# A change to a kernel

A Trainium2 kernel in Tile for eight cores. Each change is traced through the code before it is run; then its result is given, and at the end why.

## The inputs

From the reference program:

~~~python
D_MODEL = 1024
BATCH = 1
SEQ = 256
DEPTH = 1
DEC_BATCH = 1
DEC_SEQ = 512
PAST_LEN = 128
D_MIX = D_MODEL
MLA_HEADS = 8
MLA_NOPE = 64
MLA_ROPE = 32
MLA_V = 64
Q_RANK = 256
KV_RANK = 128
DIFF_HEADS = 4
DIFF_HEAD_DIM = 64
DIFF_ROT = DIFF_HEAD_DIM // 4
ROPE_THETA = 500000.0
Q_BLOCK = 128
N_GROUPS = 4
EXPERTS_PER_GROUP = 8
N_EXPERTS = N_GROUPS * EXPERTS_PER_GROUP
TOP_K_IN_GROUP = 2
EXPERT_FF = 256
EPS = 1e-6
D_DIFF_QK = DIFF_HEADS * 2 * DIFF_HEAD_DIM
D_DIFF_V = DIFF_HEADS * 2 * DIFF_HEAD_DIM
SPLIT_POINTS = (Q_RANK, Q_RANK + KV_RANK, Q_RANK + KV_RANK + MLA_ROPE,
                Q_RANK + KV_RANK + MLA_ROPE + D_DIFF_QK,
                Q_RANK + KV_RANK + MLA_ROPE + 2 * D_DIFF_QK)
D_IN = Q_RANK + KV_RANK + MLA_ROPE + 2 * D_DIFF_QK + D_DIFF_V
kernel_name = "hybrid_mla_diffattn_hmoe_encoder"
~~~

The reference program's inputs, by name, type and shape, before any split over the cores:

~~~text
x_prompt: bfloat16 [1, 256, 1024]
x_sample: bfloat16 [1, 512, 1024]
attn_norm: bfloat16 [1, 1024]
w_in: bfloat16 [1, 1024, 1952]
q_norm: bfloat16 [1, 256]
w_uq: bfloat16 [1, 256, 768]
kv_norm: bfloat16 [1, 128]
w_ukv: bfloat16 [1, 128, 1024]
diff_lq1: bfloat16 [1, 64]
diff_lk1: bfloat16 [1, 64]
diff_lq2: bfloat16 [1, 64]
diff_lk2: bfloat16 [1, 64]
diff_subln: bfloat16 [1, 128]
w_out: bfloat16 [1, 1024, 1024]
ffn_norm: bfloat16 [1, 1024]
router_group: bfloat16 [1, 1024, 4]
router_group_bias: bfloat16 [1, 4]
router_expert: bfloat16 [1, 1024, 32]
router_expert_bias: bfloat16 [1, 32]
w_gate: bfloat16 [1, 32, 1024, 256]
w_up: bfloat16 [1, 32, 1024, 256]
w_down: bfloat16 [1, 32, 256, 1024]
final_norm: bfloat16 [1024]
~~~

## The kernel

This version passes the check below. Parts that the changes do not touch are left out, as marked.

~~~python
import numpy as np
import concourse.tile as tile
import concourse.bass as bass
from concourse import mybir
C8 = ("core_a", "core_b", "hbm")
BF = mybir.dt.bfloat16
F16 = mybir.dt.float16
F32 = mybir.dt.float32
F32R = mybir.dt.float32r
ACT = mybir.ActivationFunctionType
OP = mybir.AluOpType
AX = mybir.AxisListType
GROUPS = [list(range(8))]
EPS = 1e-6
SLOTS = 388
CAP = 386
I32 = mybir.dt.int32
U16 = mybir.dt.uint16
LAMBDA_INIT = 0.8 - 0.6 * float(np.exp(-0.0))
def input_shard_spec():
    return {
        "w_uq": (None, None, C8),
        "w_ukv": (None, None, C8),
    }
def _rope_tab(n, rot):
    half = rot // 2
    inv = 500000.0 ** (-np.arange(half, dtype=np.float32) / np.float32(half))
    ang = np.arange(n, dtype=np.float32)[:, None] * inv[None, :].astype(np.float32)
    c, s = np.cos(ang).astype(np.float32), np.sin(ang).astype(np.float32)
    return np.concatenate([c, c], 1), np.concatenate([-s, s], 1)
def kernel(tc, ins, outs):
    nc = tc.nc
    PE, DVE, ACTE, POOL, SP = nc.tensor, nc.vector, nc.scalar, nc.gpsimd, nc.sync
# ... lines 34 to 58 left out
    with ExitStack() as es:
# ... lines 60 to 65 left out
        def psum(tag, shape, dt=F32):
            return pp.tile(shape, dt, name=tag, tag=tag, bufs=1 if tag == "acc" else 2)
        dmy = pp.tile([128, 512], F32, name="dmy", tag="dmy", bufs=1)
        def warm(n, rhs):
            with tc.high_priority(-4000):
                for _ in range(n):
                    PE.matmul(dmy[:, 0:rhs.shape[-1]], lhsT=ones_b[:], rhs=rhs, start=True, stop=True)
        idf = cp.tile([128, 128], F32, name="idf")
        gv = cp.tile([128, 30], BF, name="gv")
# ... lines 75 to 83 left out
        wlat = wp.tile([128, 8, 416], BF, name="wlat")
        wd = wp.tile([128, 8, 256], BF, name="wdiff")
        xts = [ap.tile([128, 1024], BF, name=f"xt{i}") for i in range(6)]
        def xload(i):
            src = ins["x_prompt"][0, i * 128:(i + 1) * 128, :] if i < 2 else ins["x_sample"][0, (i - 2) * 128:(i - 1) * 128, :]
            SP.dma_start(out=xts[i][:], in_=src)
# ... lines 90 to 96 left out
        xo = ap.tile([96, 1024], BF, name="xo")
# ... lines 98 to 103 left out
        ocst = cp.tile([96, 64], F32, name="ocst")
        SP.dma_start(out=ocst[:], in_=t_ocs[bass.ds(pid * 96, 96), :])
        dcst = cp.tile([128, 6, 32], F32, name="dcst")
        SP.dma_start(out=dcst[:], in_=t_dcs[:, :].rearrange("p (i c) -> p i c", i=6))
        mcst = cp.tile([128, 2, 768], F32, name="mcst")
        SP.dma_start(out=mcst[64:96], in_=t_mcs[:, :].rearrange("p (i c) -> p i c", i=2))
        wuq = wp.tile([128, 2, 96], BF, name="wuq")
        SP.dma_start(out=wuq[:], in_=ins["w_uq"][0].rearrange("(p k) n -> p k n", k=2))
        wukv = wp.tile([128, 128], BF, name="wukv")
        SP.dma_start(out=wukv[:], in_=ins["w_ukv"][0])
        lamv = cp.tile([128, 4, 64], BF, name="lamv")
        for j, n in enumerate(["diff_lq1", "diff_lk1", "diff_lq2", "diff_lk2"]):
            SP.dma_start(out=lamv[:, j, :], in_=ins[n][0:1, :].to_broadcast([128, 64]))
        rw = wp.tile([128, 8, 36], BF, name="rw")
        SP.dma_start(out=rw[:, :, 0:4], in_=ins["router_group"][0].rearrange("(p k) n -> p k n", k=8))
        SP.dma_start(out=rw[:, :, 4:36], in_=ins["router_expert"][0].rearrange("(p k) n -> p k n", k=8))
        rb = cp.tile([96, 36], BF, name="rb")
        SP.dma_start(out=rb[:, 0:4], in_=ins["router_group_bias"][0:1, :].to_broadcast([96, 4]))
        SP.dma_start(out=rb[:, 4:36], in_=ins["router_expert_bias"][0:1, :].to_broadcast([96, 32]))
        fng = cp.tile([96, 1024], BF, name="fng")
        SP.dma_start(out=fng[:], in_=ins["final_norm"].rearrange("(o n) -> o n", o=1).to_broadcast([96, 1024]))
        wout = wp.tile([128, 8, 1024], BF, name="wout")
        for h in range(2):
            SP.dma_start(out=wout[:, 4 * (1 - h):4 * (1 - h) + 4, :], in_=ins["w_out"][0].rearrange("(k p) n -> p k n", p=128)[:, 4 * (1 - h):4 * (1 - h) + 4, :])
        wg = wp.tile([128, 4, 8, 256], BF, name="wg")
        wu = wp.tile([128, 4, 8, 256], BF, name="wu")
        wdn = wp.tile([128, 4, 2, 1024], BF, name="wdn")
        rth = cp.tile([128, 640], F16, name="rth")
        SP.dma_start(out=rth[:], in_=t_rt[:, :])
        idb = cp.tile([128, 128], BF, name="idb")
        DVE.tensor_copy(idb[:], idf[:])
        idh = cp.tile([128, 128], F16, name="idh")
        DVE.tensor_copy(idh[:], idf[:])
        ones_b = cp.tile([128, 128], BF, name="ones_b")
        POOL.memset(ones_b[:], 1.0)
        wones = cp.tile([128, 256], BF, name="wones")
        POOL.memset(wones[:], 1.0)
        wones2 = cp.tile([128, 256], BF, name="wones2")
        POOL.memset(wones2[:], 1.0)
        ones_h = cp.tile([128, 128], F16, name="ones_h")
        POOL.memset(ones_h[:], 1.0)
        ones_f = cp.tile([128, 128], F32, name="ones_f")
        POOL.memset(ones_f[:], 1.0)
        ones_r = cp.tile([128, 128], F32R, name="ones_r")
        DVE.tensor_copy(ones_r[:], ones_f[:])
        g = cp.tile([128, 28], F32, name="g")
        DVE.tensor_copy(g[:, 0:8], gv[:, 0:8])
        DVE.tensor_copy(g[:, 8:28], gv[:, 8:28])
        epst = cp.tile([128, 1], F32, name="epst")
        POOL.memset(epst[:], EPS)
        up1 = rth[:, 0:96]
        lp = cp.tile([128, 2, 64], F32, name="lp")
        DVE.tensor_tensor(lp[:], in0=lamv[:, 0::2, :], in1=lamv[:, 1::2, :], op=OP.mult)
        ls = cp.tile([128, 2], F32, name="ls")
        DVE.reduce_sum(ls[:], lp[:], axis=AX.X)
        le = cp.tile([128, 2], F32, name="le")
        ACTE.activation(le[:], ls[:], ACT.Exp)
        nlam = cp.tile([128, 1], F32, name="nlam")
        DVE.scalar_tensor_tensor(nlam[:], in0=le[:, 1:2], scalar=-LAMBDA_INIT, in1=le[:, 0:1], op0=OP.add, op1=OP.subtract)
        warm(30, wones[:])
        def rstd_of(out, ssq, n):
            np_ = out.shape[0]
            ACTE.activation(out, ssq, ACT.Ln, bias=epst[:np_, 0:1], scale=1.0 / n)
            ACTE.activation(out, out, ACT.Exp, scale=-0.5)
        junk = ap.tile([128, 1024], BF, name="junk")
        junk2 = ap.tile([128, 1024], BF, name="junk2")
        ssq = ap.tile([128, 7], F32, name="ssq")
        rst = ap.tile([128, 7], F32, name="rst")
        xoT = cp.tile([128, 8, 96], BF, name="xoT")
        def gained(xt, n, keep):
            tp = psum("st", [128, 8, n], BF)
            for k in range(8):
                PE.transpose(tp[:, k, :], xt[:n, k::8], idb[:n, :n])
            f = xp.tile([128, 8, n], F32, name="xf", tag="xf", bufs=1)
            DVE.tensor_tensor(f[:], in0=tp[:], in1=g[:, 0:8].unsqueeze(2).to_broadcast([128, 8, n]), op=OP.mult)
            ACTE.copy(keep[:], tp[:])
            hi = xp.tile([128, 8, n], BF, name="xh", tag="xh", bufs=1)
            ACTE.copy(hi[:], f[:])
            lo = xp.tile([128, 8, n], BF, name="xl", tag="xl", bufs=1)
            DVE.tensor_tensor(lo[:], in0=f[:], in1=hi[:], op=OP.subtract)
            return hi, lo
        wdh = wp.tile([128, 8, 256], BF, name="wdh")
        wdl = wp.tile([128, 8, 256], BF, name="wdl")
# ... lines 187 to 190 left out
        wdf = xp.tile([128, 2, 256], F32, name="wdf", tag="xf", bufs=1)
        POOL.tensor_tensor(wdf[:], in0=wd[:, 6:8, :], in1=g[:, 6:8].unsqueeze(2).to_broadcast([128, 2, 256]), op=OP.mult)
        POOL.tensor_tensor(wdl[:, 6:8, :], in0=wdf[:], in1=wdh[:, 6:8, :], op=OP.subtract)
        qk = ap.tile([128, 6, 128], F32, name="qk")
        vdh = ap.tile([128, 6, 128], F16, name="vdh")
        vdl = ap.tile([128, 6, 128], F16, name="vdl")
        qk4 = qk[:].rearrange("p i (c d) -> p i c d", c=2)
        r1 = ap.tile([128, 6, 2, 16], F32, name="r1")
        r2 = ap.tile([128, 6, 2, 16], F32, name="r2")
        qhl = ap.tile([128, 6, 128], F16, name="qhl")
        khh = ap.tile([128, 6, 128], F16, name="khh")
        kll = ap.tile([128, 6, 128], F16, name="kll")
        qT = ap.tile([128, 768], F16, name="qT")
        kTh = ap.tile([128, 768], F16, name="kTh")
        kTl = ap.tile([128, 768], F16, name="kTl")
        def xproj(i):
# ... lines 207 to 209 left out
            xT = xp.tile([128, 8, 128], BF, name="xT", tag="xT", bufs=3)
# ... lines 211 to 223 left out
            DVE.scalar_tensor_tensor(vdl[:, i, :], in0=pr[:, 128:256], scalar=rst[:, i:i + 1], in1=vdh[:, i, :], op0=OP.mult, op1=OP.subtract)
        def qkfinish(i0, i1):
            n = i1 - i0
            s_ = slice(i0, i1)
            def tab(lo_, hi_):
                return dcst[:, s_, lo_:hi_].unsqueeze(2).to_broadcast([128, n, 2, hi_ - lo_])
            POOL.tensor_tensor(r1[:, s_], in0=qk4[:, s_, :, 0:16], in1=tab(0, 16), op=OP.mult)
# ... lines 231 to 252 left out
        c = ap.tile([96, 512], F32, name="c")
        POOL.memset(c[:, 384:512], 0.0)
        DVE.tensor_scalar(c[:, 0:384], in0=lat[:, 0:384], scalar1=rst[:96, 6:7], scalar2=None, op0=OP.mult)
        kpe = ap.tile([96, 32], F32, name="kpe")
        DVE.tensor_scalar(kpe[:], in0=lat[:, 384:416], scalar1=rst[:96, 6:7], scalar2=None, op0=OP.mult)
        csq = ap.tile([96, 2], F32, name="csq")
        ACTE.activation(junk[:96, 0:256], c[:, 0:256], ACT.Square, accum_out=csq[:, 0:1])
        ACTE.activation(junk[:96, 256:384], c[:, 256:384], ACT.Square, accum_out=csq[:, 1:2])
        crs = ap.tile([96, 2], F32, name="crs")
# ... lines 262 to 265 left out
        kt1 = ap.tile([96, 32], F32, name="kt1")
        kt2 = ap.tile([96, 32], F32, name="kt2")
# ... lines 268 to 275 left out
        ctf = ap.tile([128, 4, 96], F32, name="ctf")
        ACTE.copy(ctf[:, 3, :], ctp[:, 3, :])
        DVE.tensor_tensor(ctf[:, 0:3, :], in0=ctp[:, 0:3, :], in1=g[:, 24:27].unsqueeze(2).to_broadcast([128, 3, 96]), op=OP.mult)
        cth = ap.tile([128, 2, 4, 96], F16, name="cth")
        ACTE.copy(cth[:, 0], ctf[:])
        DVE.tensor_tensor(cth[:, 1], in0=ctf[:], in1=cth[:, 0], op=OP.subtract)
        call = ap.tile([128, 8, 2, 4, 96], F16, name="call")
# ... lines 283 to 291 left out
        REG = [(0, 256), (256, 512)]
        def attention(nm, s_pairs, v_parts, scale, dst):
            for (c0, n) in ((256, 512), (0, 256)):
                i0, nt = c0 // 128, n // 128
                ops = psum("acc", [128, n])
                for q in range(nt):
# ... lines 298 to 301 left out
                    mx = xp.tile([128, 4], F32, name="mx" + nm, tag="mx", bufs=3)
                    DVE.tensor_reduce(mx[:, 0:1], sp[:], axis=AX.X, op=OP.max, negate=True)
                    DVE.tensor_scalar(mx[:, 1:2], in0=mx[:, 0:1], scalar1=scale, scalar2=None, op0=OP.mult)
                    P = xp.tile([128, 512], F16, name="P" + nm, tag="P", bufs=3)
# ... lines 306 to 312 left out
                    PT = xp.tile([128, 4, 128], F16, name="PT" + nm, tag="PT", bufs=3)
# ... lines 314 to 319 left out
        def gated(dma, after):
            tc.add_manual_dep(dma.ins, after.ins.name, mybir.DependencyInfo(mybir.DependencyClass.Sync, mybir.DependencyReason.DATA), reason="load after exchange")
        def alltoall(dst, src):
            with tc.collective(replica_groups=GROUPS, shared_outs=[dst[:]], sems=1) as cc:
                (recv,) = cc.sems
                inc = cc.remote_dma_broadcast_einops(dst[:], src[:], remote_sem=recv, rearrange="R p S f -> S p R f")
                cc.wait_inc(recv, inc, acquire=[dst[:]])
        ALL = slice(0, 128)
        od = ap.tile([128, 8, 96], F32, name="od")
        attention("d", [(qT, kTh, ALL), (qT, kTl, ALL)], [vdh, vdl], 0.125, od)
        ed = cp.tile([128, 8, 96], F32, name="ed")
        alltoall(ed, od)
        wrot = wp.tile([128, 2, 32], BF, name="wrot")
        DVE.tensor_scalar(wrot[:, :, 0:16], in0=wuq[:, :, 80:96], scalar1=-1.0, scalar2=None, op0=OP.mult)
        DVE.tensor_copy(wrot[:, :, 16:32], wuq[:, :, 64:80])
        wv2 = wp.tile([128, 128], BF, name="wv2")
        DVE.tensor_copy(wv2[:, 0:64], wukv[:, 64:128])
        DVE.tensor_copy(wv2[:, 64:128], wukv[:, 64:128])
        qmh = ap.tile([96, 768], F16, name="qmh")
        qml = ap.tile([96, 768], F16, name="qml")
        kmh = ap.tile([96, 768], F16, name="kmh")
        kml = ap.tile([96, 768], F16, name="kml")
        qmf = ap.tile([96, 768], F32, name="qmf")
        qt1 = ap.tile([96, 512], F32, name="qt1")
        vmh = ap.tile([128, 6, 128], F16, name="vmh")
        vml = ap.tile([128, 6, 128], F16, name="vml")
        def cat(c0):
            return (0, 32) if c0 == 0 else (32, 96)
        call_seen = None
        for (c0, n) in REG[::-1]:
# ... lines 350 to 377 left out
        ckn = ap.tile([128, 2, 768], F16, name="ckn")
# ... lines 379 to 389 left out
        om = ap.tile([128, 8, 96], F32, name="om")
        K96 = slice(0, 96)
        attention("m", [(qmh, kmh, K96), (qml, kmh, K96), (qmh, kml, K96)], [vmh, vml], float(96 ** -0.5), om)
        mxh = cp.tile([128, 8, 96], F16, name="mxh")
        mxl = cp.tile([128, 8, 96], F16, name="mxl")
        of = cp.tile([128, 4, 96], F32, name="of")
        dseen = DVE.scalar_tensor_tensor(of[:], in0=ed[:, 1::2, :], scalar=nlam[:, 0:1], in1=ed[:, 0::2, :], op0=OP.mult, op1=OP.add)
        for e in (1, 0, 2, 3):
            gated(SP.dma_start(out=wdn[:, e], in_=ins["w_down"][0, bass.ds(pid + 8 * e, 1)].rearrange("o (p k) n -> p (o k) n", k=2)), dseen)
        osq = cp.tile([128, 4, 96], F32R, name="osq")
        DVE.tensor_tensor(osq[:], in0=of[:], in1=of[:], op=OP.mult)
        oms = psum("mm", [128, 4 * 96])
        PE.matmul(oms[:], lhsT=ones_r[:], rhs=osq[:].rearrange("p h f -> p (h f)"), start=True, stop=True)
        ors = cp.tile([128, 4, 96], F32, name="ors")
        rstd_of(ors[:].rearrange("p h f -> p (h f)"), oms[:], 128)
        DVE.tensor_tensor(of[:], in0=of[:], in1=ors[:], op=OP.mult)
        sgl = cp.tile([128, 1], F32, name="sgl")
        DVE.tensor_scalar(sgl[:], in0=g[:, 27:28], scalar1=1.0 - LAMBDA_INIT, scalar2=None, op0=OP.mult)
        DVE.tensor_scalar(of[:], in0=of[:], scalar1=sgl[:, 0:1], scalar2=None, op0=OP.mult)
        ACTE.copy(mxh[:, 4:8, :], of[:])
        DVE.tensor_tensor(mxl[:, 4:8, :], in0=of[:], in1=mxh[:, 4:8, :], op=OP.subtract)
        po = [psum("tp", [128, 4, 96]) for _ in range(2)]
        def outproj(mh, kts):
            for m in range(4):
                mm = mh * 4 + m
                for t in (mxh, mxl):
                    for kt in kts:
                        PE.matmul(po[mh][:, m, :], lhsT=wout[:, kt, mm::8], rhs=t[:, kt, :], start=(m == 0 and kt == 4 and t is mxh), stop=(m == 3 and kt == 3 and t is mxl))
        outproj(0, [4, 5, 6, 7])
        outproj(1, [4, 5, 6, 7])
        em = cp.tile([128, 8, 96], F32, name="em")
        alltoall(em, om)
        es1.close()
        ap = es.enter_context(tc.sbuf_pool(name="act2", bufs=1, reuse_waits="tile"))
        for par in range(2):
            rows = slice(64 * par, 64 * par + 64)
            (ACTE.copy if par else DVE.tensor_copy)(mxh[rows, 0:4, :], em[rows, par::2, :])
        for par in range(2):
            rows = slice(64 * par, 64 * par + 64)
            DVE.tensor_tensor(mxl[rows, 0:4, :], in0=em[rows, par::2, :], in1=mxh[rows, 0:4, :], op=OP.subtract)
        x2 = ap.tile([128, 8, 96], F32, name="x2")
        t32 = ap.tile([128, 8, 96], F32, name="t32")
        thi = ap.tile([128, 8, 96], BF, name="thi")
        tlo = ap.tile([128, 8, 96], BF, name="tlo")
        xsq = ap.tile([128, 8, 96], F32R, name="xsq")
        lg = psum("mm", [96, 36])
        sb_ = psum("st", [128, 96])
        sc_ = psum("mm", [96, 2])
        tall = [ap.tile([128, 8, 96, 4], BF, name=f"tall{h}", tag=f"tall{h}") for h in range(2)]
        gl = ap.tile([96, 8, 4], F32, name="gl")
        gbc = ap.tile([128, 8, 96], BF, name="gbc")
# ... lines 441 to 444 left out
        for h in range(2):
            hs = slice(4 * h, 4 * h + 4)
            DVE.tensor_tensor(x2[:, hs, :], in0=po[h][:], in1=xoT[:, hs, :], op=OP.add)
            ACTE.activation(xsq[:, hs, :], x2[:, hs, :], ACT.Square)
            DVE.tensor_tensor(t32[:, hs, :], in0=x2[:, hs, :], in1=g[:, 8 + 4 * h:12 + 4 * h].unsqueeze(2).to_broadcast([128, 4, 96]), op=OP.mult)
            for k in range(4 * h, 4 * h + 4):
                PE.matmul(sc_[:], lhsT=xsq[:, k, :], rhs=ones_r[:, 0:2], start=(k == 0), stop=(k == 7))
            ACTE.copy(thi[:, hs, :], t32[:, hs, :])
            DVE.tensor_tensor(tlo[:, hs, :], in0=t32[:, hs, :], in1=thi[:, hs, :], op=OP.subtract)
            for t in (thi, tlo):
                for k in range(4 * h, 4 * h + 4):
# ... lines 456 to 458 left out
        rsc = ap.tile([96, 1], F32, name="rsc")
        rstd_of(rsc[:], sc_[:, 0:1], 1024)
        rsb = ap.tile([128, 96], F32, name="rsb")
        rstd_of(rsb[:], sb_[:], 1024)
        def send(c_, sem, out, in_, **kw):
            assert c_.remote_dma_broadcast_einops(out, in_, remote_sem=sem, **kw) == 16
        tsend = []
        for h in range(2):
            tb = ap.tile([128, 96, 4], BF, name=f"tb{h}")
# ... lines 468 to 470 left out
        lgs = ap.tile([96, 36], F32, name="lgs")
        DVE.scalar_tensor_tensor(lgs[:], in0=lg[:], scalar=rsc[:, 0:1], in1=rb[:], op0=OP.mult, op1=OP.add)
        ngm = ap.tile([96, 1], F32, name="ngm")
        DVE.tensor_reduce(ngm[:], lgs[:, 0:4], axis=AX.X, op=OP.max, negate=True)
        ge = ap.tile([96, 4], F32, name="ge")
        gs = ap.tile([96, 1], F32, name="gs")
        ACTE.activation(ge[:], lgs[:, 0:4], ACT.Exp, bias=ngm[:, 0:1], accum_out=gs[:])
        goh = ap.tile([96, 4], F32, name="goh")
        DVE.tensor_scalar(goh[:], in0=lgs[:, 0:4], scalar1=ngm[:, 0:1], scalar2=0.0, op0=OP.add, op1=OP.is_ge)
        wsel = ap.tile([96, 8, 4], F32, name="wsel")
        el_v = lgs[:, 4:36].rearrange("p (g e) -> p e g", g=4)
        DVE.tensor_tensor(wsel[:], in0=el_v, in1=goh[:].unsqueeze(1).to_broadcast([96, 8, 4]), op=OP.mult)
        wl = ap.tile([96, 8], F32, name="wl")
        DVE.reduce_sum(wl[:], wsel[:], axis=AX.X)
        w8 = ap.tile([96, 8], F32, name="w8")
        DVE.max(w8[:], wl[:])
        nw = ap.tile([96, 1], F32, name="nw")
        DVE.tensor_scalar(nw[:], in0=w8[:, 0:1], scalar1=-1.0, scalar2=None, op0=OP.mult)
        we = ap.tile([96, 8], F32, name="we")
        ACTE.activation(we[:], wl[:], ACT.Exp, bias=nw[:, 0:1])
        wm = ap.tile([96, 8], F32, name="wm")
        ws = ap.tile([96, 1], F32, name="ws")
        DVE.scalar_tensor_tensor(wm[:], in0=wl[:], scalar=w8[:, 1:2], in1=we[:], op0=OP.is_ge, op1=OP.mult, accum_out=ws[:])
        den = ap.tile([96, 1], F32, name="den")
        DVE.tensor_tensor(den[:], in0=ws[:], in1=gs[:], op=OP.mult)
        rden = ap.tile([96, 1], F32, name="rden")
        DVE.reciprocal(rden[:], den[:])
        gates = ap.tile([96, 8, 4], F32, name="gates")
        DVE.scalar_tensor_tensor(gates[:], in0=wm[:].unsqueeze(2).to_broadcast([96, 8, 4]), scalar=rden[:, 0:1], in1=goh[:].unsqueeze(1).to_broadcast([96, 8, 4]), op0=OP.mult, op1=OP.mult)
        send(cc, cc.sems[0], gl[:], gates[:], rearrange="R p S f -> S p R f")
        send(cc, cc.sems[2], *tsend[1], repeat="R p f -> S p R f")
        cc.wait_inc(cc.sems[0], 16, acquire=[gl[:]])
        wmb = ap.tile([96, 8], BF, name="wmb")
        DVE.tensor_scalar(wmb[:], in0=wm[:], scalar1=rden[:, 0:1], scalar2=None, op0=OP.mult)
        gps = ap.tile([128, 8, 96], BF, name="gps")
        for h in range(2):
            gp = psum("tp", [128, 4, 96])
            for c_ in range(4):
                PE.matmul(gp[:, c_, :], lhsT=wmb[:, 4 * h + c_:4 * h + c_ + 1].to_broadcast([96, 128]), rhs=idb[:96, :96], start=True, stop=True)
            ACTE.copy(gps[:, 4 * h:4 * h + 4, :], gp[:])
        x2t = ap.tile([96, 8, 128], F32, name="x2t")
        for h in range(2):
            xt_ = psum("tp", [96, 4, 128])
            for k in range(4):
                PE.transpose(xt_[:, k, :], x2[:, 4 * h + k, :], idf[:])
            x2c = ACTE.copy(x2t[:, 4 * h:4 * h + 4, :], xt_[:])
        gated(ACTE.preload_act_table_set("silu_and_others"), x2c)
        send(cc, cc.sems[3], gbc[:], gps[:], rearrange="R p S f -> S p R f")
        cc.wait_inc(cc.sems[1], 16, acquire=[tall[0][:]])
        cc.wait_inc(cc.sems[2], 16, acquire=[tall[1][:]])
        cc.wait_inc(cc.sems[3], 16, acquire=[gbc[:]])
        x1.close()
        BIG = 16384.0
        M = ap.tile([96, 4, 8], F16, name="M")
        DVE.tensor_scalar(M[:], in0=gl[:].rearrange("p r g -> p g r"), scalar1=0.0, scalar2=None, op0=OP.is_gt)
        Mf = M[:].rearrange("p g r -> p (g r)")
        Mi = ap.tile([96, 32], F16, name="Mi")
        DVE.tensor_tensor_scan(Mi[:], ones_h[:96, 0:32], Mf, 0.0, op0=OP.mult, op1=OP.add)
        qp_ = psum("mm", [96, 32])
        PE.matmul(qp_[:], lhsT=up1[:96, :], rhs=Mf, start=True, stop=False)
        PE.matmul(qp_[:], lhsT=ones_h[:96, :96], rhs=Mi[:], start=False, stop=True)
        cum = psum("st", [96, 4])
        PE.matmul(cum[:], lhsT=ones_h[:96, :96], rhs=Mi[:, 7::8], start=True, stop=True)
        NY = 2 * SLOTS + 1
        ys = [ap.tile([128, NY, 2], BF, name=f"ys{q}") for q in range(4)]
        for q in range(4):
            POOL.memset(ys[q][:, SLOTS:NY, :], 0.0)
        jidx = ap.tile([128, 48], U16, name="jidx")
        slz0 = ap.tile([96, 8], F32, name="slz0")
        def book(base, xg, gs_, nm):
            cl = ap.tile([96, 4], F32, name="cl" + nm, tag="clr")
            DVE.tensor_scalar(cl[:], in0=cum[:], scalar1=float(-base), scalar2=0.0, op0=OP.add, op1=OP.max)
            DVE.tensor_scalar(cl[:], in0=cl[:], scalar1=float(CAP), scalar2=None, op0=OP.min)
            sR = ap.tile([96, 1], F32, name="sR" + nm, tag="sRr")
            DVE.tensor_scalar(sR[:], in0=cl[:, 3:4], scalar1=-1.0, scalar2=float(SLOTS - 1 - base) - BIG, op0=OP.mult, op1=OP.add)
            MA = ap.tile([96, 4, 8], F32, name="MA" + nm, tag="MAr")
            q3 = qp_[:].rearrange("p (g r) -> p g r", g=4)
            if base == 0:
                DVE.scalar_tensor_tensor(MA[:], in0=q3, scalar=float(CAP), in1=M[:], op0=OP.is_lt, op1=OP.mult)
            else:
                DVE.scalar_tensor_tensor(MA[:], in0=q3, scalar=float(base), in1=M[:], op0=OP.is_ge, op1=OP.mult)
            qs = ap.tile([96, 4, 8], F32, name="qs" + nm, tag="qsr")
            DVE.scalar_tensor_tensor(qs[:, 0:2, :], in0=q3[:, 0:2, :], scalar=float(1 - base) - BIG, in1=MA[:, 0:2, :], op0=OP.add, op1=OP.mult)
            DVE.scalar_tensor_tensor(qs[:, 2:4, :], in0=q3[:, 2:4, :], scalar=sR[:, 0:1], in1=MA[:, 2:4, :], op0=OP.add, op1=OP.mult)
            sl = ap.tile([96, 8], F32, name="sl" + nm, tag="slr")
            DVE.reduce_sum(sl[:], qs[:].rearrange("p g r -> p r g"), axis=AX.X)
            sli = ap.tile([96, 8], I32, name="sli" + nm, tag="slir")
            DVE.tensor_scalar(sli[:], in0=sl[:], scalar1=BIG, scalar2=None, op0=OP.add)
            lo = ap.tile([96, 8], I32, name="lo" + nm, tag="lor")
            DVE.tensor_scalar(lo[:], in0=sli[:], scalar1=15, scalar2=None, op0=OP.bitwise_and)
            hi = ap.tile([96, 8], I32, name="hi" + nm, tag="hir")
            DVE.tensor_scalar(hi[:], in0=sli[:], scalar1=4, scalar2=None, op0=OP.arith_shift_right)
            A = ap.tile([96, 8, 16], F16, name="A" + nm, tag="Ar")
            DVE.tensor_tensor(A[:], in0=rth[:96, 96:112].unsqueeze(1).to_broadcast([96, 8, 16]), in1=lo[:].unsqueeze(2).to_broadcast([96, 8, 16]), op=OP.is_equal)
            A2 = ap.tile([96, 8, 16], F16, name="A2" + nm, tag="A2r")
            DVE.tensor_tensor(A2[:], in0=A[:], in1=rth[:96, 224:352].rearrange("p (r c) -> p r c", r=8), op=OP.mult)
            B = ap.tile([96, 8, 25], F16, name="B" + nm, tag="Br")
            DVE.tensor_tensor(B[:], in0=rth[:96, 424:449].unsqueeze(1).to_broadcast([96, 8, 25]), in1=hi[:].unsqueeze(2).to_broadcast([96, 8, 25]), op=OP.is_equal)
            ip0 = psum("mm", [16, 25])
            for r in range(8):
                PE.matmul(ip0[:], lhsT=A2[:, r, :], rhs=B[:, r, :], start=(r == 0), stop=(r == 7))
            i16 = ap.tile([16, 25], F16, name="i16" + nm, tag="i16r")
            DVE.tensor_copy(i16[:], ip0[:])
            ip = psum("mm", [128, 25])
            PE.matmul(ip[:], lhsT=rth[:16, 449:577], rhs=i16[:], start=True, stop=True)
            i4 = ap.tile([128, 25], U16, name="i4" + nm, tag="i4r")
            DVE.tensor_scalar(i4[:], in0=ip[:], scalar1=2.0, scalar2=None, op0=OP.mult)
            i1 = ap.tile([128, 25], U16, name="i1" + nm, tag="i1r")
            DVE.tensor_copy(i1[:], ip[:])
            if base == 0:
                ACTE.copy(wones2[:, 0:25], ip[:])
                warm(5, wones2[:])
            for h in range(2):
                POOL.indirect_copy(xg[h].bitcast(F32)[:, 0:389, :], tall[h][:].rearrange("p r t k -> p (r t) k").bitcast(F32), i4[:, 0:25], True)
            POOL.indirect_copy(gs_[:, 0:390], gbc[:].rearrange("p r t -> p (r t)"), i1[:, 0:25], True)
            wd4 = ap.tile([96, 4], F32, name="wd4" + nm, tag="wd4r")
            DVE.tensor_scalar(wd4[:, 0:2], in0=cl[:, 0:2], scalar1=1.0, scalar2=None, op0=OP.add)
            DVE.tensor_scalar(wd4[:, 2:4], in0=cl[:, 1:3], scalar1=cl[:, 3:4], scalar2=-1.0, op0=OP.subtract, op1=OP.mult)
            wi = ap.tile([1, 4], I32, name="wi" + nm)
            DVE.tensor_copy(wi[:, 0:2], wd4[0:1, 0:2])
            DVE.tensor_scalar(wi[:, 2:4], in0=wd4[0:1, 2:4], scalar1=1.0, scalar2=None, op0=OP.add)
            slz = slz0 if base == 0 else ap.tile([96, 8], F32, name="slzb")
            DVE.tensor_scalar(slz[:], in0=sl[:], scalar1=BIG, scalar2=float(SLOTS), op0=OP.add, op1=OP.min)
            if base:
                sm1 = ap.tile([96, 8], F32, name="sm1")
                DVE.tensor_scalar(sm1[:], in0=slz[:], scalar1=1.0, scalar2=None, op0=OP.add)
                DVE.scalar_tensor_tensor(sm1[:], in0=slz[:], scalar=float(SLOTS), in1=sm1[:], op0=OP.is_lt, op1=OP.mult)
                DVE.tensor_tensor(slz[:], in0=slz0[:], in1=sm1[:], op=OP.add)
            C6 = ap.tile([96, 8, 6], F16, name="C6" + nm, tag="C6r")
            DVE.tensor_tensor(C6[:], in0=slz[:].unsqueeze(2).to_broadcast([96, 8, 6]), in1=rth[:96, 577:583].unsqueeze(1).to_broadcast([96, 8, 6]), op=OP.mult)
            jp = psum("tp", [128, 48])
            PE.matmul(jp[:], lhsT=rth[:96, 449:577], rhs=C6[:].rearrange("p r c -> p (r c)"), start=True, stop=True)
            DVE.tensor_copy(jidx[:], jp[:])
            return wi
        def fwd(t, j):
            return t[:, 0:SLOTS] if j < 2 else t[:, SLOTS - 1::-1]
        def experts(xg, gs_, wi, c0, nm, done):
            sr = []
            for j in range(4):
                n = PE.value_load(wi[0:1, j:j + 1], min_val=1, max_val=SLOTS - 1)
                sgn = 1 if j < 2 else -1
                a8, a1 = PE.shape_register(2 * j), PE.shape_register(2 * j + 1)
                PE.move_shape([a8, a1], [[(4 * sgn, n)], [(sgn, n)]])
                sr.append((a8, a1))
            hh = ap.tile([128, 2, SLOTS], BF, name="hh" + nm, tag="hhr")
            pg = [psum("mm", [128, SLOTS]) for _ in range(2)]
            pu = [psum("st", [128, SLOTS]) for _ in range(2)]
            for t in (*pu, *pg):
                DVE.memset(t[:], 0.0)
            def gu(w_, p_, fh, e, k, start, stop):
                PE.matmul(fwd(p_, e).shape_from_register(sr[e][1]), lhsT=w_[:, e, k, fh::2], rhs=fwd(xg[k // 4][:, :, k % 4], e).shape_from_register(sr[e][0]), start=start, stop=stop)
            for fh in range(2):
                for w_, p_ in ((wu, pu[fh]), (wg, pg[fh])):
                    for e in (1, 2):
                        for k in range(4):
                            gu(w_, p_, fh, e, k, k == 0 and e == 1, False)
            for fh in range(2):
                for w_, p_ in ((wu, pu[fh]), (wg, pg[fh])):
                    for e in (1, 2):
                        for k in range(4, 8):
                            gu(w_, p_, fh, e, k, False, k == 7 and e == 2)
                    for e in (0, 3):
                        for k in range(8):
                            gu(w_, p_, fh, e, k, k == 0 and e == 0, k == 7 and e == 3)
                ug = ap.tile([128, SLOTS], BF, name="ug" + nm, tag="sg2", bufs=2)
                DVE.tensor_tensor(ug[:], in0=pu[fh][:], in1=gs_[:, 0:SLOTS], op=OP.mult)
                sg = ap.tile([128, SLOTS], BF, name="sg" + nm, tag="sg", bufs=2)
                ACTE.activation(sg[:], pg[fh][:], ACT.Silu)
                DVE.tensor_tensor(hh[:, fh, :], in0=sg[:], in1=ug[:], op=OP.mult)
            TAGS = ["tp", "acc", "tp", "mm", "st", "mm", "st", "tp"]
            for q in range(4):
                for m2 in range(2):
                    m = 2 * q + m2
                    py = psum(TAGS[m], [128, SLOTS])
                    if m in (5, 6):
                        ACTE.copy(py[:], zer[:])
                    else:
                        DVE.memset(py[:], 0.0)
                    for e in (1, 2, 0, 3):
                        for fh in range(2):
                            PE.matmul(fwd(py, e).shape_from_register(sr[e][1]), lhsT=wdn[:, e, fh, m::8], rhs=fwd(hh[:, fh, :], e).shape_from_register(sr[e][1]), start=(fh == 0 and e in (1, 0)), stop=(fh == 1 and e in (2, 3)))
                    cp_ = (ACTE.copy if m % 2 else DVE.tensor_copy)(ys[q][:, c0:c0 + SLOTS, m2], py[:])
                done(q)
            if c0 == 0:
                gated(ACTE.preload_act_table_set("natural_log_exp_and_others"), cp_)
        zer = ap.tile([128, SLOTS], BF, name="zer")
        POOL.memset(zer[:], 0.0)
        toti = ap.tile([1, 1], I32, name="toti")
        DVE.tensor_copy(toti[:], cum[0:1, 3:4])
        xga = [ap.tile([128, 400, 4], BF, name=f"xg{h}a", tag=f"xga{h}") for h in range(2)]
        gsa = ap.tile([128, 400], BF, name="gsa")
        wia = book(0, [t[:] for t in xga], gsa, "a")
        total = nc.values_load(toti[0:1, 0:1], min_val=0, max_val=768)
        with tc.If(total > CAP):
            xb = ap.tile([128, 8, 1024], BF, name="xb", tag="fin_")
            xbv = xb[:].rearrange("p a b -> p (a b)")
            xgb = [xbv[:, 1600 * h:1600 * h + 1600].rearrange("p (s k) -> p s k", k=4) for h in range(2)]
            gsb = xbv[:, 3200:3600]
            wib = book(CAP, xgb, gsb, "b")
            experts(xgb, gsb, wib, SLOTS + 1, "b", lambda q: None)
        ydt = [ap.tile([128, 400, 4], BF, name=f"yd{q}", tag=f"xga{q}") if q < 2 else ap.tile([128, 400, 4], BF, name=f"yd{q}") for q in range(4)]
        yd = [t[:].rearrange("p s k -> p (s k)")[:, 0:1536].rearrange("p (r t m) -> p r t m", r=8, m=2) for t in ydt]
        yr = [ap.tile([128, 8, 96, 4], BF, name=f"yr{h}", tag=f"tall{h}") for h in range(2)]
        yrq = [yr[q // 2][:].rearrange("p r t m -> p (r t m)")[:, 1536 * (q % 2):1536 * (q % 2) + 1536].rearrange("p (r t m) -> p r t m", r=8, m=2) for q in range(4)]
        fin_ = ap.tile([128, 8, 1024], BF, name="fin", tag="fin_")
        fin = fin_[:96]
        x3x = ExitStack()
        cc = x3x.enter_context(tc.collective(replica_groups=GROUPS, shared_outs=[yr[0][:], yr[1][:], fin], sems=5))
        def back(q):
            POOL.indirect_copy(yd[q].rearrange("p r t m -> p (r t) m").bitcast(F32), ys[q][:].bitcast(F32), jidx[:, 0:48], True)
            send(cc, cc.sems[q], yrq[q].rearrange("p r t m -> p r (t m)"), yd[q].rearrange("p r t m -> p r (t m)"), rearrange="R p S f -> S p R f")
        experts([t[:] for t in xga], gsa, wia, 0, "a", back)
        warm(12, yd[1][:, 0:2].rearrange("p r t m -> p (r t m)")[:, 0:256])
        x3 = ap.tile([96, 8, 128], F32, name="x3")
        sq = ap.tile([96, 2, 128], BF, name="sq")
        fs = ap.tile([96, 6], F32, name="fs")
        yt = ap.tile([96, 128, 8], BF, name="yt")
        fngv = fng[:].rearrange("t (p k) -> t k p", k=8)
        for q in range(4):
            cc.wait_inc(cc.sems[q], 16, acquire=[yrq[q]])
            pz = psum("mm", [96, 2, 128])
            for m in range(2):
                for r in range(8):
                    PE.matmul(pz[:, m, :], lhsT=yrq[q][:, r, :, m], rhs=idb[:], start=(r == 0), stop=(r == 7))
            hs = slice(2 * q, 2 * q + 2)
            DVE.tensor_tensor(x3[:, hs, :], in0=pz[:], in1=x2t[:, hs, :], op=OP.add)
            ACTE.activation(sq[:], x3[:, hs, :], ACT.Square, accum_out=fs[:, q:q + 1])
            if q == 2:
                DVE.reduce_sum(fs[:, 4:5], fs[:, 0:3], axis=AX.X)
                DVE.tensor_scalar(fs[:, 4:5], in0=fs[:, 4:5], scalar1=1.0 / 1024, scalar2=EPS, op0=OP.mult, op1=OP.add)
            DVE.tensor_tensor(x3[:, hs, :], in0=x3[:, hs, :], in1=fngv[:, hs, :], op=OP.mult)
        ACTE.activation(fs[:, 5:6], fs[:, 3:4], ACT.Ln, bias=fs[:, 4:5], scale=1.0 / 1024)
        ACTE.activation(fs[:, 5:6], fs[:, 5:6], ACT.Exp, scale=-0.5)
        ytv = yt[:].rearrange("t p k -> t k p")
        ACTE.activation(ytv[:, 0:3, :], x3[:, 0:3, :], ACT.Copy, scale=fs[:, 5:6])
        DVE.tensor_scalar(ytv[:, 3:8, :], in0=x3[:, 3:8, :], scalar1=fs[:, 5:6], scalar2=None, op0=OP.mult)
        send(cc, cc.sems[4], fin, yt[:].rearrange("p q k -> p (q k)"), repeat="R p f -> S p R f")
        cc.wait_inc(cc.sems[4], 16, acquire=[fin])
        x3x.close()
# ... lines 710 to 712 left out
~~~

## The check

Each version is built for the chip and then run in the instruction-level simulator with its race detector on. The run must end, and the outputs must be finite and agree with the reference within bounds. A version can fail by a data race, a semaphore race, a deadlock, NaN or inf, wrong values, a read of memory that it has not written, or a refusal by the build. The simulator fills memory that was never written with NaN and refuses most reads of bytes that still belong to an earlier tile. Tile gives a tile its slot at its first write; tiles of one tag take their slots in the order in which the code first writes them, while other ready work may be reordered; a deadlock over slots is found when the kernel is built.

## Change 1, to the kernel above

~~~diff
--- before.py
+++ after.py
@@ -427,7 +427,8 @@
         for par in range(2):
             rows = slice(64 * par, 64 * par + 64)
             DVE.tensor_tensor(mxl[rows, 0:4, :], in0=em[rows, par::2, :], in1=mxh[rows, 0:4, :], op=OP.subtract)
-        x2 = ap.tile([128, 8, 96], F32, name="x2")
+        x2_ = ap.tile([128, 8, 128], F32, name="x2", tag="x2")
+        x2 = x2_[:, :, 0:96]
         t32 = ap.tile([128, 8, 96], F32, name="t32")
         thi = ap.tile([128, 8, 96], BF, name="thi")
         tlo = ap.tile([128, 8, 96], BF, name="tlo")
@@ -507,14 +508,8 @@
             gp = psum("tp", [128, 4, 96])
             for c_ in range(4):
                 PE.matmul(gp[:, c_, :], lhsT=wmb[:, 4 * h + c_:4 * h + c_ + 1].to_broadcast([96, 128]), rhs=idb[:96, :96], start=True, stop=True)
-            ACTE.copy(gps[:, 4 * h:4 * h + 4, :], gp[:])
-        x2t = ap.tile([96, 8, 128], F32, name="x2t")
-        for h in range(2):
-            xt_ = psum("tp", [96, 4, 128])
-            for k in range(4):
-                PE.transpose(xt_[:, k, :], x2[:, 4 * h + k, :], idf[:])
-            x2c = ACTE.copy(x2t[:, 4 * h:4 * h + 4, :], xt_[:])
-        gated(ACTE.preload_act_table_set("silu_and_others"), x2c)
+            gpc = ACTE.copy(gps[:, 4 * h:4 * h + 4, :], gp[:])
+        gated(ACTE.preload_act_table_set("silu_and_others"), gpc)
         send(cc, cc.sems[3], gbc[:], gps[:], rearrange="R p S f -> S p R f")
         cc.wait_inc(cc.sems[1], 16, acquire=[tall[0][:]])
         cc.wait_inc(cc.sems[2], 16, acquire=[tall[1][:]])
@@ -529,8 +524,8 @@
         qp_ = psum("mm", [96, 32])
         PE.matmul(qp_[:], lhsT=up1[:96, :], rhs=Mf, start=True, stop=False)
         PE.matmul(qp_[:], lhsT=ones_h[:96, :96], rhs=Mi[:], start=False, stop=True)
-        cum = psum("st", [96, 4])
-        PE.matmul(cum[:], lhsT=ones_h[:96, :96], rhs=Mi[:, 7::8], start=True, stop=True)
+        cum = psum("st", [128, 4])
+        PE.matmul(cum[:], lhsT=ones_h[:96, :], rhs=Mi[:, 7::8], start=True, stop=True)
         NY = 2 * SLOTS + 1
         ys = [ap.tile([128, NY, 2], BF, name=f"ys{q}") for q in range(4)]
         for q in range(4):
@@ -538,11 +533,11 @@
         jidx = ap.tile([128, 48], U16, name="jidx")
         slz0 = ap.tile([96, 8], F32, name="slz0")
         def book(base, xg, gs_, nm):
-            cl = ap.tile([96, 4], F32, name="cl" + nm, tag="clr")
+            cl = ap.tile([128, 4], F32, name="cl" + nm, tag="clr")
             DVE.tensor_scalar(cl[:], in0=cum[:], scalar1=float(-base), scalar2=0.0, op0=OP.add, op1=OP.max)
             DVE.tensor_scalar(cl[:], in0=cl[:], scalar1=float(CAP), scalar2=None, op0=OP.min)
             sR = ap.tile([96, 1], F32, name="sR" + nm, tag="sRr")
-            DVE.tensor_scalar(sR[:], in0=cl[:, 3:4], scalar1=-1.0, scalar2=float(SLOTS - 1 - base) - BIG, op0=OP.mult, op1=OP.add)
+            DVE.tensor_scalar(sR[:], in0=cl[:96, 3:4], scalar1=-1.0, scalar2=float(SLOTS - 1 - base) - BIG, op0=OP.mult, op1=OP.add)
             MA = ap.tile([96, 4, 8], F32, name="MA" + nm, tag="MAr")
             q3 = qp_[:].rearrange("p (g r) -> p g r", g=4)
             if base == 0:
@@ -583,12 +578,21 @@
             for h in range(2):
                 POOL.indirect_copy(xg[h].bitcast(F32)[:, 0:389, :], tall[h][:].rearrange("p r t k -> p (r t) k").bitcast(F32), i4[:, 0:25], True)
             POOL.indirect_copy(gs_[:, 0:390], gbc[:].rearrange("p r t -> p (r t)"), i1[:, 0:25], True)
-            wd4 = ap.tile([96, 4], F32, name="wd4" + nm, tag="wd4r")
-            DVE.tensor_scalar(wd4[:, 0:2], in0=cl[:, 0:2], scalar1=1.0, scalar2=None, op0=OP.add)
-            DVE.tensor_scalar(wd4[:, 2:4], in0=cl[:, 1:3], scalar1=cl[:, 3:4], scalar2=-1.0, op0=OP.subtract, op1=OP.mult)
-            wi = ap.tile([1, 4], I32, name="wi" + nm)
-            DVE.tensor_copy(wi[:, 0:2], wd4[0:1, 0:2])
-            DVE.tensor_scalar(wi[:, 2:4], in0=wd4[0:1, 2:4], scalar1=1.0, scalar2=None, op0=OP.add)
+            if base == 0:
+                wd4 = ap.tile([96, 4], F32, name="wd4" + nm, tag="wd4r")
+                DVE.tensor_scalar(wd4[:, 0:2], in0=cl[:96, 0:2], scalar1=1.0, scalar2=None, op0=OP.add)
+                DVE.tensor_scalar(wd4[:, 2:4], in0=cl[:96, 1:3], scalar1=cl[:96, 3:4], scalar2=-1.0, op0=OP.subtract, op1=OP.mult)
+                wi = ap.tile([1, 4], I32, name="wi" + nm)
+                DVE.tensor_copy(wi[:, 0:2], wd4[0:1, 0:2])
+                DVE.tensor_scalar(wi[:, 2:4], in0=wd4[0:1, 2:4], scalar1=1.0, scalar2=None, op0=OP.add)
+                bounds = wi
+            else:
+                bounds = ap.tile([128, 2, 4], F32, name="bounds")
+                DVE.memset(bounds[:, 0, 0:1], 0.0)
+                DVE.tensor_scalar(bounds[:, 1, 0:2], in0=cl[:, 0:2], scalar1=2.0, scalar2=None, op0=OP.add)
+                DVE.tensor_copy(bounds[:, 0, 1:2], bounds[:, 1, 0:1])
+                DVE.tensor_scalar(bounds[:, 1, 2:4], in0=cl[:, 2:4], scalar1=cl[:, 3:4], scalar2=float(SLOTS), op0=OP.subtract, op1=OP.add)
+                DVE.tensor_scalar(bounds[:, 0, 2:4], in0=cl[:, 1:3], scalar1=cl[:, 3:4], scalar2=float(SLOTS), op0=OP.subtract, op1=OP.add)
             slz = slz0 if base == 0 else ap.tile([96, 8], F32, name="slzb")
             DVE.tensor_scalar(slz[:], in0=sl[:], scalar1=BIG, scalar2=float(SLOTS), op0=OP.add, op1=OP.min)
             if base:
@@ -601,18 +605,35 @@
             jp = psum("tp", [128, 48])
             PE.matmul(jp[:], lhsT=rth[:96, 449:577], rhs=C6[:].rearrange("p r c -> p (r c)"), start=True, stop=True)
             DVE.tensor_copy(jidx[:], jp[:])
-            return wi
+            return bounds
         def fwd(t, j):
             return t[:, 0:SLOTS] if j < 2 else t[:, SLOTS - 1::-1]
-        def experts(xg, gs_, wi, c0, nm, done):
-            sr = []
-            for j in range(4):
-                n = PE.value_load(wi[0:1, j:j + 1], min_val=1, max_val=SLOTS - 1)
-                sgn = 1 if j < 2 else -1
-                a8, a1 = PE.shape_register(2 * j), PE.shape_register(2 * j + 1)
-                PE.move_shape([a8, a1], [[(4 * sgn, n)], [(sgn, n)]])
-                sr.append((a8, a1))
-            hh = ap.tile([128, 2, SLOTS], BF, name="hh" + nm, tag="hhr")
+        def overflow(xg, gs_, gm, bounds):
+            io = ap.tile([128, SLOTS], F16, name="io")
+            DVE.tensor_tensor_scan(io[:], ones_h[:, 0:1].to_broadcast([128, SLOTS]), ones_h[:, 0:1].to_broadcast([128, SLOTS]), 0.0, op0=OP.mult, op1=OP.add)
+            for e in range(4):
+                DVE.scalar_tensor_tensor(gm[:, e, :], in0=io[:], scalar=bounds[:, 0, e:e + 1], in1=gs_[:, 0:SLOTS], op0=OP.is_ge, op1=OP.mult)
+                DVE.scalar_tensor_tensor(gm[:, e, :], in0=io[:], scalar=bounds[:, 1, e:e + 1], in1=gm[:, e, :], op0=OP.is_lt, op1=OP.mult)
+            hh = ap.tile([128, 2, SLOTS], BF, name="hhb", tag="hhr")
+            with tc.For_i(0, 4, 1) as i:
+                for fh in range(2):
+                    pu, pg = psum("acc", [128, SLOTS]), psum("tp", [128, SLOTS])
+                    for w_, p_ in ((wu, pu), (wg, pg)):
+                        for k in range(8):
+                            PE.matmul(p_[:], lhsT=w_[:, bass.ds(i, 1), k, fh::2], rhs=xg[k // 4][:, 0:SLOTS, k % 4], start=(k == 0), stop=(k == 7))
+                    ug = ap.tile([128, SLOTS], BF, name="ugb", tag="sg2", bufs=2)
+                    DVE.tensor_tensor(ug[:], in0=pu[:], in1=gm[:, bass.ds(i, 1), :], op=OP.mult)
+                    sg = ap.tile([128, SLOTS], BF, name="sgb", tag="sg", bufs=2)
+                    ACTE.activation(sg[:], pg[:], ACT.Silu)
+                    DVE.tensor_tensor(hh[:, fh, :], in0=sg[:], in1=ug[:], op=OP.mult)
+                for m in range(8):
+                    py = psum("tp", [128, SLOTS])
+                    for fh in range(2):
+                        PE.matmul(py[:], lhsT=wdn[:, bass.ds(i, 1), fh, m::8], rhs=hh[:, fh, :], start=(fh == 0), stop=(fh == 1))
+                    yv = ys[m // 2][:, SLOTS + 1:NY, m % 2]
+                    DVE.tensor_tensor(yv, in0=py[:], in1=yv, op=OP.add)
+        def experts(xg, gs_, sr, done):
+            hh = ap.tile([128, 2, SLOTS], BF, name="hha", tag="hhr")
             pg = [psum("mm", [128, SLOTS]) for _ in range(2)]
             pu = [psum("st", [128, SLOTS]) for _ in range(2)]
             for t in (*pu, *pg):
@@ -632,9 +653,9 @@
                     for e in (0, 3):
                         for k in range(8):
                             gu(w_, p_, fh, e, k, k == 0 and e == 0, k == 7 and e == 3)
-                ug = ap.tile([128, SLOTS], BF, name="ug" + nm, tag="sg2", bufs=2)
+                ug = ap.tile([128, SLOTS], BF, name="uga", tag="sg2", bufs=2)
                 DVE.tensor_tensor(ug[:], in0=pu[fh][:], in1=gs_[:, 0:SLOTS], op=OP.mult)
-                sg = ap.tile([128, SLOTS], BF, name="sg" + nm, tag="sg", bufs=2)
+                sg = ap.tile([128, SLOTS], BF, name="sga", tag="sg", bufs=2)
                 ACTE.activation(sg[:], pg[fh][:], ACT.Silu)
                 DVE.tensor_tensor(hh[:, fh, :], in0=sg[:], in1=ug[:], op=OP.mult)
             TAGS = ["tp", "acc", "tp", "mm", "st", "mm", "st", "tp"]
@@ -649,10 +670,9 @@
                     for e in (1, 2, 0, 3):
                         for fh in range(2):
                             PE.matmul(fwd(py, e).shape_from_register(sr[e][1]), lhsT=wdn[:, e, fh, m::8], rhs=fwd(hh[:, fh, :], e).shape_from_register(sr[e][1]), start=(fh == 0 and e in (1, 0)), stop=(fh == 1 and e in (2, 3)))
-                    cp_ = (ACTE.copy if m % 2 else DVE.tensor_copy)(ys[q][:, c0:c0 + SLOTS, m2], py[:])
+                    cp_ = (ACTE.copy if m % 2 else DVE.tensor_copy)(ys[q][:, 0:SLOTS, m2], py[:])
                 done(q)
-            if c0 == 0:
-                gated(ACTE.preload_act_table_set("natural_log_exp_and_others"), cp_)
+            gated(ACTE.preload_act_table_set("natural_log_exp_and_others"), cp_)
         zer = ap.tile([128, SLOTS], BF, name="zer")
         POOL.memset(zer[:], 0.0)
         toti = ap.tile([1, 1], I32, name="toti")
@@ -660,14 +680,20 @@
         xga = [ap.tile([128, 400, 4], BF, name=f"xg{h}a", tag=f"xga{h}") for h in range(2)]
         gsa = ap.tile([128, 400], BF, name="gsa")
         wia = book(0, [t[:] for t in xga], gsa, "a")
+        sr = []
+        for j in range(4):
+            n = PE.value_load(wia[0:1, j:j + 1], min_val=1, max_val=SLOTS - 1)
+            sgn = 1 if j < 2 else -1
+            a8, a1 = PE.shape_register(2 * j), PE.shape_register(2 * j + 1)
+            PE.move_shape([a8, a1], [[(4 * sgn, n)], [(sgn, n)]])
+            sr.append((a8, a1))
         total = nc.values_load(toti[0:1, 0:1], min_val=0, max_val=768)
         with tc.If(total > CAP):
             xb = ap.tile([128, 8, 1024], BF, name="xb", tag="fin_")
             xbv = xb[:].rearrange("p a b -> p (a b)")
             xgb = [xbv[:, 1600 * h:1600 * h + 1600].rearrange("p (s k) -> p s k", k=4) for h in range(2)]
             gsb = xbv[:, 3200:3600]
-            wib = book(CAP, xgb, gsb, "b")
-            experts(xgb, gsb, wib, SLOTS + 1, "b", lambda q: None)
+            overflow(xgb, gsb, xbv[:, 3600:3600 + 4 * SLOTS].rearrange("p (e s) -> p e s", e=4), book(CAP, xgb, gsb, "b"))
         ydt = [ap.tile([128, 400, 4], BF, name=f"yd{q}", tag=f"xga{q}") if q < 2 else ap.tile([128, 400, 4], BF, name=f"yd{q}") for q in range(4)]
         yd = [t[:].rearrange("p s k -> p (s k)")[:, 0:1536].rearrange("p (r t m) -> p r t m", r=8, m=2) for t in ydt]
         yr = [ap.tile([128, 8, 96, 4], BF, name=f"yr{h}", tag=f"tall{h}") for h in range(2)]
@@ -679,16 +705,24 @@
         def back(q):
             POOL.indirect_copy(yd[q].rearrange("p r t m -> p (r t) m").bitcast(F32), ys[q][:].bitcast(F32), jidx[:, 0:48], True)
             send(cc, cc.sems[q], yrq[q].rearrange("p r t m -> p r (t m)"), yd[q].rearrange("p r t m -> p r (t m)"), rearrange="R p S f -> S p R f")
-        experts([t[:] for t in xga], gsa, wia, 0, "a", back)
-        warm(12, yd[1][:, 0:2].rearrange("p r t m -> p (r t m)")[:, 0:256])
+        experts([t[:] for t in xga], gsa, sr, back)
+        x2t = ap.tile([96, 8, 128], F32, name="x2t")
+        for h in range(2):
+            xt_ = psum("tp", [96, 4, 128])
+            for k in range(4):
+                PE.transpose(xt_[:, k, :], x2[:, 4 * h + k, :], idf[:])
+            ACTE.copy(x2t[:, 4 * h:4 * h + 4, :], xt_[:])
+        warm(3, yd[1][:, 0:2].rearrange("p r t m -> p (r t m)")[:, 0:256])
         x3 = ap.tile([96, 8, 128], F32, name="x3")
+        x3g_ = ap.tile([128, 8, 128], F32, name="x3g", tag="x2")
+        x3g = x3g_[:96]
         sq = ap.tile([96, 2, 128], BF, name="sq")
         fs = ap.tile([96, 6], F32, name="fs")
         yt = ap.tile([96, 128, 8], BF, name="yt")
         fngv = fng[:].rearrange("t (p k) -> t k p", k=8)
         for q in range(4):
             cc.wait_inc(cc.sems[q], 16, acquire=[yrq[q]])
-            pz = psum("mm", [96, 2, 128])
+            pz = psum("mm" if q % 2 else "st", [96, 2, 128])
             for m in range(2):
                 for r in range(8):
                     PE.matmul(pz[:, m, :], lhsT=yrq[q][:, r, :, m], rhs=idb[:], start=(r == 0), stop=(r == 7))
@@ -698,12 +732,12 @@
             if q == 2:
                 DVE.reduce_sum(fs[:, 4:5], fs[:, 0:3], axis=AX.X)
                 DVE.tensor_scalar(fs[:, 4:5], in0=fs[:, 4:5], scalar1=1.0 / 1024, scalar2=EPS, op0=OP.mult, op1=OP.add)
-            DVE.tensor_tensor(x3[:, hs, :], in0=x3[:, hs, :], in1=fngv[:, hs, :], op=OP.mult)
+            DVE.tensor_tensor(x3g[:, hs, :], in0=x3[:, hs, :], in1=fngv[:, hs, :], op=OP.mult)
         ACTE.activation(fs[:, 5:6], fs[:, 3:4], ACT.Ln, bias=fs[:, 4:5], scale=1.0 / 1024)
         ACTE.activation(fs[:, 5:6], fs[:, 5:6], ACT.Exp, scale=-0.5)
         ytv = yt[:].rearrange("t p k -> t k p")
-        ACTE.activation(ytv[:, 0:3, :], x3[:, 0:3, :], ACT.Copy, scale=fs[:, 5:6])
-        DVE.tensor_scalar(ytv[:, 3:8, :], in0=x3[:, 3:8, :], scalar1=fs[:, 5:6], scalar2=None, op0=OP.mult)
+        ACTE.activation(ytv[:, 0:4, :], x3g[:, 0:4, :], ACT.Copy, scale=fs[:, 5:6])
+        DVE.tensor_scalar(ytv[:, 4:8, :], in0=x3g[:, 4:8, :], scalar1=fs[:, 5:6], scalar2=None, op0=OP.mult)
         send(cc, cc.sems[4], fin, yt[:].rearrange("p q k -> p (q k)"), repeat="R p f -> S p R f")
         cc.wait_inc(cc.sems[4], 16, acquire=[fin])
         x3x.close()
~~~

### Trace

1. Hunks in order.
 - `x2_` becomes a [128, 8, 128] F32 tile with tag "x2", and `x2` is its 0:96 view.
 - The `x2t` block leaves the routing phase. The silu preload is now gated on `gpc`.
 - `cum` goes from 96 to 128 partitions (PSUM tag "st"), and `cl` goes to 128, with `[:96]` slices at its 96-row uses.
 - `book` returns `wi` for base 0 and a new [128, 2, 4] F32 `bounds` for base 386.
 - New `overflow` has a mask `gm`, an `io` ramp and a `For_i` over four experts, using PSUM "acc" and "tp". It adds into `ys`.
 - `experts` takes a ready `sr`, loaded before the `If`. `gm` lies in `xbv[:, 3600:5152]`.
 - `x2t` is built after `experts`, and the warm count is 3. `x3g` reuses tag "x2", `pz` alternates "st" and "mm", and the final scale splits 4/4.

2. `x2` view. Its writer is `DVE.tensor_tensor(x2[:, hs, :], in0=po[h][:], ...)`, for hs 0:4 and 4:8, all 96 columns. The readers are `xsq`, `t32` and the moved transposes `x2[:, 4 * h + k, :]`, k to 7, each [128, 96]. Columns 96..127 are neither written nor read here. Lines 441-444 and 456-458 are left out. All printed reads are covered.

3. Preload. `gpc` is bound in both trips, so the gate uses h = 1's copy. Could an Exp come after silu is loaded? The routing exponentials `ge` and `we` feed `gates` and `wmb`, and `wmb` feeds the `gp` matmuls behind `gpc`. So they precede the gate by data, and the Ln/Exp of `rsc` and `rsb` stand earlier on ScalarE. Closed.

4. `cum`. lhsT `ones_h[:96, :]` is [96, 128] and rhs `Mi[:, 7::8]` is [96, 4], so the output is [128, 4], one start/stop matmul. Every partition receives the same sums. `ones_h` is memset in full. `cl[:]` and `cum[:]` agree at 128 rows, and `sR`, `wd4` read `cl[:96]`. `toti` still reads row 0. No row is missing a writer.

5. Does the mask match the slots? Group counts are inclusive: cl0 ≤ cl1 ≤ cl2 ≤ cl3 ≤ 386. Groups 0 and 1 get slot rank + 1, where rank is exclusive and counted from base. Groups 2 and 3 get rank - cl3 + 387. So group 0 holds 1..cl0, group 1 cl0+1..cl1, group 2 cl1-cl3+387..cl2-cl3+386, group 3 cl2-cl3+387..386. The scan over ones gives `io` = s + 1, from 1 to 388, exact in F16.
 - e=0: 0 ≤ s+1 < cl0+2, so s ≤ cl0.
 - e=1: s from cl0+1 to cl1.
 - e=2: s+1 ≥ cl1-cl3+388 and < cl2-cl3+388, the range above.
 - e=3: the upper bound is 388, so s ≤ 386.
 Slot 0 under e=0 is a dummy that the old length cl0+1 also computed. Values agree.

6. `bounds` writes: [0, 0:1] by memset, [1, 0:2] by cl+2, [0, 1:2] copied from [1, 0:1] after that, [1, 2:4] and [0, 2:4] by subtract then add. All eight entries have a writer before `overflow`. The F16 scan output has a passing sibling in the same op: `Mi` is F16 with the same mult/add.

7. `gm`: 4 × 388 = 1552 elements from 3600 end at 5152, inside 8192. `gsb` is 3200:3600 and `xgb` ends at 3200, so nothing overlaps. `gs_[:, 0:390]` is filled and 388 are read. The second mask op runs in place over identical elements, so no shifted overlap arises.

8. Loop by hand. Trip i=0, fh=0: `pu` takes acc, `pg` a tp slot; eight matmuls each, start at k=0, stop at k=7, one 1552-byte output in its own bank. `ug` reads `pu`, `sg` reads `pg`, `hh[:, 0]` is written. fh=1 takes acc again after `ug` has read it, and the other tp slot. Then eight `py` rotate through two tp slots, each freed by its DVE add. That is ten tp tiles a trip, for i=1 and i=3 alike. Each release needs only work written earlier, so no slot cycle appears. `jp` is freed by the `jidx` copy before the loop.

9. Accumulation: `yv = ys[m // 2][:, SLOTS + 1:NY, m % 2]` is 389..776, 388 columns. POOL memset 388..776 to zero first. Four adds in bf16 then sum; masked experts contribute exactly zero because `ug` is multiplied by 0 and inputs are gathered finite rows. `jidx` for overflow is 388 + slot + 1, matching column 389 + slot.

10. Dynamic operands. `w_[:, bass.ds(i, 1), k, fh::2]` is [128, 1, 128], and `gm[:, bass.ds(i, 1), :]` is [128, 1, 388] against 2-D `pu` and `ug`. Element counts match per partition, and the partition stays dim 0, as the Trainium skill's page "SBUF — State Buffer" requires. Whether the builder insists on equal rank is not shown; this stays a residual build risk. VectorE gets one PSUM input here and in the `yv` add, within the limit on page "PSUM — Partial Sum Buffer".

11. Registers. `sr` is now loaded once, before `If`, from `wia`, with values cl0+1, cl1+1, cl3-cl1+1 and cl3-cl2+1, all ≤ 387 inside max 387. `overflow` sets no shape register, so both paths reach `experts` with the same eight. The loop index needs ordinary registers; how many remain is not printed.

12. `x2t` after `experts`: the "tp" tile [96, 4, 128] F32 is 2048 bytes, one bank. Both copies precede `x3`'s first add by data. `x3g` takes `x2`'s slot at the first `x3g` write, which depends on `x3`, hence `x2t`, hence all eight transposes: the previous tenant's reads are behind it, so no cycle and no stale read.

13. Tail: q=0..3 use st, mm, st, mm. `cum`'s last readers are `book` and `toti`, long before. ScalarE reads `x3g[:, 0:4]` (q 0,1) and DVE 4:8 (q 2,3), so all eight columns of `yt` are written. `Square` still reads the ungained `x3`. Send counts and waits on `cc.sems` are unaltered. SBUF growth is about 1 KiB for `x2_`, 776 bytes for `io` and 32 for `bounds`; the total cannot be formed.

14. Weighing: no race, stale byte or wrong index was found. What remains is builder acceptance of the dynamic [128, 1, n] operands and the loop inside `If`. The riskiest new access is the read-add of `yv`, closed by `POOL.memset(ys[q][:, SLOTS:NY, :], 0.0)`. The forecast is a pass, with a build refusal as the main alternative.

Verdict before the run: it passes the check (chance of passing: 70 in 100).

### Result

The version passed the check.

## Why change 1 passed

A near version deadlocked:

~~~text
concourse.bass_interp.DeadlockException: Deadlock detected!
Tile st_1595 (needed by I-1583, BassTileLoopBlock from kernel.py::618) is waiting for a slot of tag 'st' (without tag= or offset=, a tile's tag is its name) of pool 'ps' (bufs=2); only 1 of that tag's slots is held (by st_1354), but this control-flow block can't start until as many are free as its body uses.
If the tiles on a line above must be live at the same time, raise bufs= for their tag or give some of them another tag.
Core 0, ins I-2309, BassTileRelease from test.py::544 deadlocked waiting for instruction I-1608, InstMatmult from kernel.py::623 to complete in instruction I-2309
[cut]
~~~

From that version to this one:

~~~diff
--- before.py
+++ after.py
@@ -618,5 +618,5 @@
             with tc.For_i(0, 4, 1) as i:
                 for fh in range(2):
-                    pu, pg = psum("st", [128, SLOTS]), psum("mm", [128, SLOTS])
+                    pu, pg = psum("acc", [128, SLOTS]), psum("tp", [128, SLOTS])
                     for w_, p_ in ((wu, pu), (wg, pg)):
                         for k in range(8):
~~~

The riskiest place was the PSUM tags of the new `tc.For_i(0, 4, 1)` inside `tc.If(total > CAP)`. The line that keeps it right is `pu, pg = psum("acc", [128, SLOTS]), psum("tp", [128, SLOTS])`.

The near version differs only there, with "st" and "mm". Its body makes two "st" tiles, one per `fh`, and "st" has two slots. The message says one was held, by `st_1354`, and that the control-flow block "can't start until as many are free as its body uses". That rule comes from the message.

`st_1354` is likely `cum`, made as `cum = psum("st", [128, 4])` before the `If` and read by `cl` in `book(CAP, ...)` inside it. The message does not tie `st_1354` to a line of the kernel, nor say which tile's release waits for I-1608. `qp_` likely stood in the same position for "mm" (not run).

The passing line avoids both tags. The printed "tp" tile just before the loop is `jp`, made in `book` and read out by `DVE.tensor_copy(jidx[:], jp[:])`. "acc" has one slot, and no printed tile of that tag is live across the loop entry; `attention` is partly left out.

The near version gives no program, since Tile finds such a deadlock at build.

On a chip. No chip run of this version is shown, and a pass in the simulator leaves that open.

The trace in hindsight. The forecast was right. Step 8 came nearest: it took the slots as "acc" and "tp", counted ten "tp" tiles a trip correctly, and freed `jp` before the loop. It did not ask whether all the slots the body needs are free at loop entry, which is the rule in the message, nor who last held "acc".

Step 12 gives a wrong reason. The first `x3` add reads `x2t[:, 0:2, :]`, which only the h = 0 copy writes, so by data only four of the eight transposes stand behind it and behind the first `x3g` write. The reuse is safe because the slot of `x2_` is released only after all its readers, the h = 1 transposes included. Step 3 places the `rsb` Ln/Exp earlier by written order; that is not shown by data. Step 10's doubt about dynamic `[128, 1, n]` operands and step 11's about loop registers are settled for the build by the pass.

To carry over. When a dynamic loop is put inside an `If`, check for each pool tag its body uses that enough slots are free when the loop block starts, counting tiles made before the `If` and still read inside it.
